# Adaptive-norm block with two-way gated linear attention and sixteen routed experts

A Trainium2 kernel in raw Bass, and a series of changes to it. Each change is traced through the code, then its result is given.

The kernel runs one program per engine, and the five programs are ordered only by semaphores. After modulation, projections, chunked gated linear attention in two directions and pooling, the mixed result goes through an output projection into `x2`, and a router picks rows for 16 experts. For each expert the Pool engine gathers 80 rows into `xg`, the Tensor engine turns them and multiplies them with weights that stream through the ring `raw`, and each weight unit is split into `w_hi` (Scalar engine) and `w_lo` (Vector engine). The down products collect in `bank[2]` and `bank[3]`, the Vector engine scales them into `yrow`, and the Pool engine adds `yrow` into `acc_dram` with an indexed scatter. A last normalization reads `acc_dram` back and writes the two token outputs.

## The inputs

The reference program's inputs, by name, type and shape:

~~~text
x_prompt: float32 [1, 128, 1024]
x_sample: float32 [1, 512, 1024]
state_gla_fwd: float32 [1, 1, 4, 64, 128]
state_gla_bwd: float32 [1, 1, 4, 64, 128]
c: float32 [1, 1024]
c_ctx: float32 [1024]
norm_mix_g: float32 [1, 1024]
w_ada: float32 [1, 1024, 6144]
b_ada: float32 [1, 6144]
w_in: float32 [1, 1024, 2080]
w_a_up_f: float32 [1, 16, 256]
b_a_f: float32 [1, 256]
w_a_up_b: float32 [1, 16, 256]
b_a_b: float32 [1, 256]
gla_norm_g: float32 [1, 128]
w_pool: float32 [1, 4, 128, 128]
pool_scale: float32 [1, 512]
w_out: float32 [1, 1024, 1024]
norm_ffn_g: float32 [1, 1024]
w_router: float32 [1, 1024, 16]
w_e_gate: float32 [1, 16, 1024, 2816]
w_e_up: float32 [1, 16, 1024, 2816]
w_e_down: float32 [1, 16, 2816, 1024]
final_norm_g: float32 [1024]
~~~

## The kernel

This version passes the check below. Parts that the changes do not touch are left out, as marked.

~~~python
from contextlib import ExitStack
import concourse.bass as bass
from concourse import mybir
F32 = mybir.dt.float32
F32R = mybir.dt.float32r
U32 = mybir.dt.uint32
ALU = mybir.AluOpType
ACT = mybir.ActivationFunctionType
AX_X = mybir.AxisListType.X
P = 128
D = 1024
KD = D // P
L_LAT, L_CTX = 512, 128
T_LAT = L_LAT // P
TILES = T_LAT + 1
NTOK = L_LAT + L_CTX
LAT, CTX = 0, 1
HEADS, DK, DV, CHUNK = 4, 64, 128, 64
HP = HEADS // 2
RANK = 16
POOLS = (2, 4, 8, 16)
GRID_W = 64
EXPERTS = 16
FF = 2816
CAP_LAT, CAP_CTX = 2 * L_LAT // EXPERTS, 2 * L_CTX // EXPERTS
SLOTS = CAP_LAT + CAP_CTX
EPS = 1e-6
UNIT = 2048
RING = 11
PRE_RING = 3
SPLIT = 3
GROUP = 256
GROUPS = FF // GROUP
EXP_UNITS = 3 * GROUPS
assert EXP_UNITS % RING == 0 and EXP_UNITS % SPLIT == 0
ADA_FIRST = 4
ADA_BLOCKS = 6 * D // 512
PRE = [("ada", b, kh) for b in range(ADA_FIRST) for kh in range(2)]
WIN_BLOCKS = (0, 512, 1568, 1024)
# ... lines 40 to 45 left out
NPRE = len(PRE)
assert NPRE % PRE_RING == 0 and NPRE % SPLIT == 0
V_C, V_CCTX, V_BADA, V_GMIX, V_GFFN, V_GGLA, V_PSC, V_ROWS = 0, 8, 16, 64, 72, 80, 81, 85
K_ID, K_TRIF, K_TRIB, K_POOL, K_SEL, K_COLS = 0, 128, 256, 384, 384 + 8 * 128, 384 + 8 * 128 + 3 * 128
def expert_units():
    order = [("gate", 0), ("up", 0)]
    for g in range(1, GROUPS):
        order += [("gate", g), ("up", g), ("down", g - 1)]
    return order + [("down", GROUPS - 1)]
UNITS = expert_units()
AT = {u: j for j, u in enumerate(UNITS)}
def state_slot(t, c, direction, start):
    first = (0, 9)[direction] if t < T_LAT else (18, 21)[direction]
    n = (2 * t if t < T_LAT else 0) + c
    return first + (n + (direction == 1) if start else n + (direction == 0))
def build(nc, x_prompt, x_sample, state_fwd, state_bwd, c, c_ctx, norm_mix_g, w_ada, b_ada, w_in,
# ... lines 62 to 65 left out
    with ctx:
        base = (nc.sbuf_base + 63) // 64 * 64
        KB = 1024
        RAW = base
        HT = RAW + PRE_RING * UNIT * 4
        ST = HT + 40 * KB
        SPL = RAW + RING * UNIT * 4
        DR = SPL + 2 * SPLIT * UNIT * 4
        EX = DR + 40 * KB
        def at(name, shape, dt, offset):
            return nc.alloc_sbuf_tensor_at(name, shape, dt, offset=offset)
# ... lines 77 to 80 left out
        def keep(name, shape, dt=F32):
            size = 4
            for n in shape[1:]:
                size *= n
            t = at(name, shape, dt, here[0])
            here[0] += (size + 31) // 32 * 32
            return t
# ... lines 88 to 115 left out
        S = at("S", [P, 24, HP, DV], F32, ST)
# ... lines 117 to 131 left out
        kst = at("kst", [P, 2, 4, P], F32, HT + 36 * KB)
        on = at("on", [P, TILES, HEADS, P], F32, HT + 20 * KB)
        pT = at("pT", [P, 4, NTOK], F32, HT + 30 * KB)
        ojunk = at("ojunk", [P, P], F32, DR)
# ... lines 136 to 167 left out
        def pool_mat(g, s):
            k = K_POOL + (2 * g + s) * P
            return const[:, k:k + P]
        def sel(n, width):
            return const[0:5, K_SEL + n * P:K_SEL + n * P + width]
        bank = [ctx.enter_context(nc.psum_tensor(f"bank{n}", [P, 512], F32)) for n in range(8)]
        def o_bank(t, par):
            b = bank[(0, 1, 2)[t // 2] if par == 0 else (3, 4, 7)[t // 2]]
            return b[:, t % 2 * 256:t % 2 * 256 + 256].rearrange("p (h v) -> p h v", h=HP)
        xs_dram = nc.dram_tensor("xs_dram", (NTOK, D), F32).ap()
        xn2_dram = nc.dram_tensor("xn2_dram", (NTOK, D), F32).ap()
        acc_dram = nc.dram_tensor("acc_dram", (NTOK, D), F32).ap()
        def sem(name):
            return ctx.enter_context(nc.semaphore(name))
        vec_in, const_in, xlat_in, xctx_in, pos_in = map(sem, ("vec_in", "const_in", "xlat_in", "xctx_in", "pos_in"))
        small_in, up_in, state_in, xs_out, x_back, fin_in = map(sem, ("small_in", "up_in", "state_in", "xs_out", "x_back", "fin_in"))
        bias_in = [sem(f"bias_in{n}") for n in range(2)]
        raw_full = [sem(f"raw_full{n}") for n in range(RING)]
        acc_out, xn2_out, xg_in, scattered, fin_n, out_done = map(sem, (
            "acc_out", "xn2_out", "xg_in", "scattered", "fin_n", "out_done"))
        acc_back = [sem(f"acc_back{t}") for t in range(TILES)]
        hi_done, lo_done, unit_used = map(sem, ("hi_done", "lo_done", "unit_used"))
        act_step, dve_step, pool_step = map(sem, ("act_step", "dve_step", "pool_step"))
        cleared, pool_turn = sem("cleared"), sem("pool_turn")
        vecT_ps, vecT_sb, cond_hi, cond_lo = map(sem, ("vecT_ps", "vecT_sb", "cond_hi", "cond_lo"))
        x_pos, x_sq, x_rt, x_norm = map(sem, ("x_pos", "x_sq", "x_rt", "x_norm"))
        mod_row, mod_ps, mod_done = map(sem, ("mod_row", "mod_ps", "mod_done"))
        xT_ps, hl_done, hc_done, h_hi, h_lo = map(sem, ("xT_ps", "hl_done", "hc_done", "h_hi", "h_lo"))
        wza_h, wza_l, za_ps, za_sb = map(sem, ("wza_h", "wza_l", "za_ps", "za_sb"))
        la_ps, la_ln, la_done = map(sem, ("la_ps", "la_ln", "la_done"))
        win_ps, evac_act, evac_dve = map(sem, ("win_ps", "evac_act", "evac_dve"))
        g_s1, g_exp, g_kst, g_attn, g_kstT, g_mask, g_kcopy, g_kv, g_kvs = map(sem, (
            "g_s1", "g_exp", "g_kst", "g_attn", "g_kstT", "g_mask", "g_kcopy", "g_kv", "g_kvs"))
        scan_done, o_ps, o_sq, o_rt, o_n = map(sem, ("scan_done", "o_ps", "o_sq", "o_rt", "o_n"))
        p_ps, p_sb, m_ps, m_hi, m_lo = map(sem, ("p_ps", "p_sb", "m_ps", "m_hi", "m_lo"))
        wo_ps, wo_ev, x2_sq, x2_rt, x2_n = map(sem, ("wo_ps", "wo_ev", "x2_sq", "x2_rt", "x2_n"))
        r_ps, r_lat, r_ctx, r_lg, r_lgs, r_lt, r_sub, r_exp, r_pr, r_prT, r_prs = map(sem, (
            "r_ps", "r_lat", "r_ctx", "r_lg", "r_lgs", "r_lt", "r_sub", "r_exp", "r_pr", "r_prT", "r_prs"))
        topk, idx_ps, idx_sb = map(sem, ("topk", "idx_ps", "idx_sb"))
        xe_ps, xe_mul, xe_mod, xe_h, xe_l = map(sem, ("xe_ps", "xe_mul", "xe_mod", "xe_h", "xe_l"))
        silu_done, hid_done, hidT_ps, hidT_h, hidT_l, y_done, gate_set = map(sem, (
            "silu_done", "hid_done", "hidT_ps", "hidT_h", "hidT_l", "y_done", "gate_set"))
        y_free = sem("y_free")
        f_sq, f_rt, f_done = map(sem, ("f_sq", "f_rt", "f_done"))
        def rows(ap):
            return ap.rearrange("(k p) n -> p k n", p=P)
        def pre_source(n):
            kind, b, kh = PRE[n]
            if kind == "ada":
                w, c0 = w_ada[0], b * 512
            elif kind == "win":
                w, c0 = w_in[0], WIN_BLOCKS[b]
            else:
                w, c0 = w_out[0], b * 512
            return rows(w[kh * 512:(kh + 1) * 512, c0:c0 + 512])
        def expert_source(e, kind, g):
            cols = slice(g * GROUP, (g + 1) * GROUP)
            if kind == "down":
                return rows(w_e_down[0, e, cols, :])
            w = w_e_gate if kind == "gate" else w_e_up
            return rows(w[0, e, :, cols])
        def raw_need(j, i):
            before = NPRE // PRE_RING if j % RING < PRE_RING else 0
            return 16 * (before + j // RING + 1) + i * (16 * (EXP_UNITS // RING))
        def unit(j, i):
            return NPRE + j + i * EXP_UNITS
        def tile_rows(dram, s):
            lo, hi = (0, L_LAT) if s == LAT else (L_LAT, NTOK)
            return dram[lo:hi, :].rearrange("(t p) d -> p t d", p=P)
        block = ctx.enter_context(nc.Block())
        @block.sync
        def _(sp):
            def load(dst, src, done):
                sp.dma_start(dst, src).then_inc(done, 16)
            for row, v, n in ((V_C, c[0], KD), (V_CCTX, c_ctx, KD), (V_BADA, b_ada[0], 48),
                              (V_GMIX, norm_mix_g[0], KD), (V_GFFN, norm_ffn_g[0], KD),
                              (V_GGLA, gla_norm_g[0], 1), (V_PSC, pool_scale[0], 4)):
                load(vecs[row:row + n, :], v.rearrange("(k p) -> k p", p=P), vec_in)
            load(const[:, :], consts, const_in)
            load(x_all[:, 0:T_LAT, :], x_sample[0].rearrange("(t p) d -> p t d", p=P), xlat_in)
            load(x_all[:, T_LAT, :], x_prompt[0], xctx_in)
            load(pos_sb[:, :, :], pos.rearrange("(t p) d -> p t d", p=P), pos_in)
            for n in range(NPRE):
                if n >= PRE_RING:
                    sp.wait_ge(lo_done, n - PRE_RING + 1)
                load(raw[:, n % PRE_RING, :].rearrange("p (k n) -> p k n", k=4), pre_source(n),
                     raw_full[n % PRE_RING])
                if n == 2:
                    load(wza[:, :, :], rows(w_in[0, :, 1536:1568]), small_in)
                    load(wpool[:, :, :], w_pool[0].rearrange("g c d -> c g d"), small_in)
                    load(wrt[:, :, :], rows(w_router[0]), small_in)
                if n == WOUT0 - 1:
                    sp.wait_ge(o_ps, TILES)
                    sp.wait_ge(state_in, 16 * 8)
                    load(x2[:, 0:T_LAT, :], tile_rows(xs_dram, LAT), x_back)
                    load(x2[:, T_LAT, :], x_prompt[0], x_back)
            def expert_load(j, e):
                kind, g = UNITS[j]
                parts = 8 if kind != "down" else 2
                load(raw[:, j % RING, :].rearrange("p (k n) -> p k n", k=parts),
                     expert_source(e, kind, g), raw_full[j % RING])
            for j in range(EXP_UNITS):
                if j < PRE_RING:
                    sp.wait_ge(lo_done, NPRE - PRE_RING + j + 1)
                elif j == PRE_RING:
                    sp.wait_ge(m_lo, 16)
                elif j == 8:
                    sp.wait_ge(x2_n, TILES)
                    sp.wait_ge(acc_out, 32)
                elif j >= RING:
                    sp.wait_ge(lo_done, unit(j - RING, 0) + 1)
                expert_load(j, 0)
            with sp.Fori(1, EXPERTS) as i:
                for j in range(EXP_UNITS):
                    sp.wait_ge(lo_done, unit(j - RING, i) + 1)
                    expert_load(j, i)
            sp.wait_ge(lo_done, unit(0, EXPERTS))
            sp.dma_start(fin_g[:, :], final_norm_g.unsqueeze(0).broadcast_to([P, D])).then_inc(fin_in, 16)
            sp.wait_ge(scattered, 16 * EXPERTS)
            for t in range(TILES):
                load(acc_sb[:, t, :], acc_dram[t * P:(t + 1) * P, :], acc_back[t])
            for t in range(TILES):
                sp.wait_ge(f_done, t + 1)
                dst = y_sample[0, t * P:(t + 1) * P, :] if t < T_LAT else y_prompt[0]
                load(dst, acc_sb[:, t, :], out_done)
            sp.wait_ge(out_done, 16 * TILES)
        @block.gpsimd
        def _(pool):
            n = [0]
            def step(ins):
                n[0] += 1
                ins.then_inc(pool_step, 1)
                pool.wait_ge(pool_step, n[0])
# ... lines 301 to 313 left out
            def bias_row(b):
                if b >= 2:
                    pool.wait_ge(mod_ps, b - 1)
                pool.dma_start(modrow[4:5, b % 2, :], b_ada[0:1, b * 512:(b + 1) * 512]).then_inc(bias_in[b % 2], 16)
# ... lines 318 to 323 left out
            for direction, st in ((0, state_fwd), (1, state_bwd)):
                t, ch = (0, 0) if direction == 0 else (T_LAT - 1, 1)
                slot = state_slot(t, ch, direction, True)
                for hp in range(HP):
                    pool.dma_start(S[:, slot, hp, :], st[0, 0, 2 * hp:2 * hp + 2].rearrange("a d v -> (a d) v")).then_inc(state_in, 16)
                slot = state_slot(T_LAT, 0 if direction == 0 else 1, direction, True)
                nc.gpsimd.memset(S[:, slot, :, :], 0.0).then_inc(cleared, 1)
            for b in range(ADA_FIRST, ADA_BLOCKS):
                bias_row(b)
                if b == ADA_FIRST + 1:
                    pool.wait_ge(scan_done, 1)
                    for direction, out in ((0, out_fwd), (1, out_bwd)):
                        slot = state_slot(T_LAT, 1 if direction == 0 else 0, direction, False)
                        for hp in range(HP):
                            pool.dma_start(out[0, 0, 2 * hp:2 * hp + 2].rearrange("a d v -> (a d) v"), S[:, slot, hp, :]).then_inc(state_in, 16)
            pool.wait_ge(wo_ev, 2 * TILES)
# ... lines 340 to 342 left out
            pool.dma_start(tile_rows(xn2_dram, LAT), xn2[:, 0:T_LAT, :]).then_inc(xn2_out, 16)
            pool.dma_start(xn2_dram[L_LAT:NTOK, :], xn2[:, T_LAT, :]).then_inc(xn2_out, 16)
            pool.wait_ge(xn2_out, 32)
            def gather(e, k):
                step(nc.gpsimd.tensor_copy(idx_g[:, :], idxT[:, e]))
                nc.gpsimd.indirect_dma_start(
                    out=xg[:, :], out_offset=None, in_=xn2_dram[:, :],
                    in_offset=bass.IndirectOffsetOnAxis(ap=idx_g[:, 0:1], axis=0)).then_inc(xg_in, 16)
            pool.wait_ge(idx_sb, 2)
            gather(slice(0, 1), 0)
            steps0 = n[0]
            def rows_of(i, last):
                if not last:
                    pool.wait_ge(xe_ps, 2 * i + 2)
                    pool.wait_ge(xg_in, 16 * i + 16)
                    nc.gpsimd.tensor_copy(idx_g[:, :], idxT[:, bass.ds(i + 1, 1)]).then_inc(pool_step, 1)
                    pool.wait_ge(pool_step, 2 * i + steps0 + 1)
                    pool.sem_inc(pool_turn, 1)
                    nc.gpsimd.indirect_dma_start(
                        out=xg[:, :], out_offset=None, in_=xn2_dram[:, :],
                        in_offset=bass.IndirectOffsetOnAxis(ap=idx_g[:, 0:1], axis=0)).then_inc(xg_in, 16)
                nc.gpsimd.tensor_copy(idx_s[:, :], idxT[:, bass.ds(i, 1)]).then_inc(pool_step, 1)
                pool.wait_ge(pool_step, 2 * i + steps0 + (1 if last else 2))
                pool.wait_ge(y_done, 2 * i + 4)
                pool.sem_inc(pool_turn, 1)
                nc.gpsimd.indirect_dma_start(
                    out=acc_dram[:, :], out_offset=bass.IndirectOffsetOnAxis(ap=idx_s[:, 0:1], axis=0),
                    in_=yrow[:, :], in_offset=None,
                    compute_op=ALU.add).then_inc(scattered, 16)
                pool.wait_ge(scattered, 16 * i + 16)
                pool.sem_inc(y_free, 1)
            pool.wait_ge(acc_out, 32)
            pool.sem_inc(y_free, 1)
            with pool.Fori(0, EXPERTS - 1) as i:
                rows_of(i, False)
            rows_of(EXPERTS - 1, True)
        @block.scalar
        def _(act):
            n = [0]
            def step(ins):
                n[0] += 1
                ins.then_inc(act_step, 1)
                act.wait_ge(act_step, n[0])
            def high(u):
                act.wait_ge(raw_full[u % PRE_RING], 16 * (u // PRE_RING + 1))
                if u >= SPLIT:
                    act.wait_ge(unit_used, u - SPLIT + 1)
                nc.scalar.copy(w_hi[:, u % SPLIT, :], raw[:, u % PRE_RING, :]).then_inc(hi_done, 1)
            act.wait_ge(vecT_ps, 1)
            nc.scalar.copy(vecT[:, :], bank[7][:, 0:V_ROWS]).then_inc(vecT_sb, 1)
            act.wait_ge(vecT_sb, 1)
            step(nc.scalar.activation(silu_c[:, :], vecT[:, 0:16], ACT.Silu))
            act.wait_ge(cleared, 5)
            nc.scalar.copy(cond[:, :, 0:2], silu_c[:, :].rearrange("p (s k) -> p k s", s=2)).then_inc(cond_hi, 1)
            high(0)
            high(1)
            high(2)
            for t in range(TILES):
# ... lines 401 to 405 left out
                act.wait_ge(x_sq, t + 1)
            nc.scalar.activation(rstd[:, 0:TILES], ss[:, 0:TILES], ACT.Sqrt, bias=eps[:, :], scale=1.0 / D).then_inc(x_rt, 1)
            def mod_rows(b):
                act.wait_ge(unit_used, (2 * b + 2) if b < ADA_FIRST else ADA0 + 2 * (b - ADA_FIRST) + 2)
                if b >= 2:
                    act.wait_ge(mod_ps, b - 1)
                nc.scalar.copy(modrow[0:4, b % 2, :], bank[5 + b % 2][0:4, :]).then_inc(mod_row, 1)
# ... lines 413 to 419 left out
            def h_lat(k):
                act.wait_ge(xT_ps, k + 1)
                if k == 0:
                    act.wait_ge(mod_done, ADA_FIRST + 1)
                if k >= 2:
                    act.wait_ge(h_lo, k - 1)
                nc.scalar.activation(htmp[:, k % 2, 0:L_LAT], bank[2 * (k % 2)][:, :], ACT.Identity,
                                     bias=modT[:, k, LAT:LAT + 1], scale=scaleA[:, k, LAT:LAT + 1]).then_inc(hl_done, 1)
# ... lines 428 to 453 left out
            def gla_exp(t):
                act.wait_ge(g_s1, t + 1)
                if t >= 2:
                    act.wait_ge(g_mask, t - 1)
                bT = bank[t % 2][:, :].rearrange("p (c t) -> p c t", c=4)
                nc.scalar.activation(eb[:, t % 2], bT, ACT.Exp, scale=1.0 / 16).then_inc(g_exp, 1)
                nc.scalar.activation(enb[:, t % 2], bT, ACT.Exp, scale=-1.0 / 16).then_inc(g_exp, 1)
            gla_exp(0)
            for t in range(TILES):
# ... lines 463 to 471 left out
                for ch in range(2):
                    act.wait_ge(g_kv, 2 * t + ch + 1)
                    kv = bank[7 - ch][:, :].rearrange("p (a h v) -> p a h v", a=2, h=HP)
                    for direction in range(2):
                        slot = state_slot(t, ch, direction, False)
                        nc.scalar.copy(S[:, slot], kv[:, direction]).then_inc(g_kvs, 1)
            for t in range(TILES):
                act.wait_ge(o_ps, min(t | 1, TILES - 1) + 1)
                for h in range(HEADS):
                    nc.scalar.activation(ojunk[:, :], o_bank(t, h % 2)[:, h // 2, :], ACT.Square,
                                         accum_out=ss[:, t * HEADS + h:t * HEADS + h + 1]).then_inc(o_sq, 1)
                    act.wait_ge(o_sq, t * HEADS + h + 1)
            nc.scalar.activation(rstd[:, :], ss[:, :], ACT.Sqrt, bias=eps[:, :], scale=1.0 / DV).then_inc(o_rt, 1)
            for b in range(ADA_FIRST, ADA_BLOCKS):
                u = ADA0 + 2 * (b - ADA_FIRST)
# ... lines 487 to 504 left out
            for t in range(TILES):
                act.wait_ge(wo_ev, TILES + t + 1)
                nc.scalar.activation(junk2[:, :], x2[:, t, :], ACT.Square, accum_out=ss[:, t:t + 1]).then_inc(x2_sq, 1)
                act.wait_ge(x2_sq, t + 1)
            nc.scalar.activation(rstd[:, 0:TILES], ss[:, 0:TILES], ACT.Sqrt, bias=eps[:, :], scale=1.0 / D).then_inc(x2_rt, 1)
            for k in range(KD):
                act.wait_ge(r_ps, k + 1)
# ... lines 512 to 517 left out
            def high_of(j, i):
                act.wait_ge(raw_full[j % RING], raw_need(j, i))
                act.wait_ge(unit_used, unit(j - SPLIT, i) + 1)
                nc.scalar.copy(w_hi[:, j % SPLIT, :], raw[:, j % RING, :]).then_inc(hi_done, 1)
            def rows_high(i):
                act.wait_ge(xe_mod, 2 * i + 2)
                nc.scalar.copy(xe_hi[:, :, :], xem[:, :, :]).then_inc(xe_h, 1)
            def silu(g, i):
                act.wait_ge(unit_used, unit(AT["up", g], i) + 1)
                nc.scalar.activation(sg[:, g % 2, :], bank[g % 2][0:SLOTS, 0:GROUP], ACT.Silu).then_inc(silu_done, 1)
            def hidden_high(g, i):
                act.wait_ge(hidT_ps, i * GROUPS + g + 1)
                nc.scalar.copy(hT2_hi[:, g % 2], bank[4 + g % 2][:, 0:2 * SLOTS].rearrange("p (c s) -> p c s", c=2)).then_inc(hidT_h, 1)
# ... lines 531 to 558 left out
            for t in range(TILES):
                act.wait_ge(acc_back[t], 16)
                nc.scalar.activation(fjunk[:, :], acc_sb[:, t, :], ACT.Square, accum_out=ss[:, t:t + 1]).then_inc(f_sq, 1)
                act.wait_ge(f_sq, t + 1)
                nc.scalar.activation(rstd[:, t:t + 1], ss[:, t:t + 1], ACT.Sqrt, bias=eps[:, :], scale=1.0 / D).then_inc(f_rt, 1)
        @block.vector
        def _(dve):
            n = [0]
            def step(ins):
                n[0] += 1
                ins.then_inc(dve_step, 1)
                dve.wait_ge(dve_step, n[0])
            def low(u):
                dve.wait_ge(hi_done, u + 1)
                nc.vector.tensor_tensor(w_lo[:, u % SPLIT, :], raw[:, u % PRE_RING, :], w_hi[:, u % SPLIT, :], ALU.subtract).then_inc(lo_done, 1)
# ... lines 574 to 583 left out
            for t in range(TILES):
                nc.vector.tensor_scalar(xn[:, t, :], x_all[:, t, :], rstd[:, t:t + 1], None, ALU.mult).then_inc(x_norm, 1)
            def mod_columns(b):
                dve.wait_ge(mod_ps, b + 1)
                q = bank[7][:, 32 * (b % 2):32 * (b % 2) + 20].rearrange("p (j r) -> p j r", j=4)
                bias = vecT[:, V_BADA + 4 * b:V_BADA + 4 * b + 4].unsqueeze(2).broadcast_to([P, 4, 2])
                step(nc.vector.tensor_tensor(modP[:, :, :], q[:, :, 0:2], bias, ALU.add))
                nc.vector.tensor_tensor(modT[:, 4 * b:4 * b + 4, :], modP[:, :, :], q[:, :, 2:4], ALU.add).then_inc(mod_done, 1)
# ... lines 592 to 596 left out
            dve.wait_ge(mod_done, ADA_FIRST)
            gm = vecT[:, V_GMIX:V_GMIX + KD].unsqueeze(2).broadcast_to([P, KD, 2])
            nc.vector.scalar_tensor_tensor(out=scaleA[:, :, :], in0=modT[:, 8:16, :], scalar=1.0, in1=gm, op0=ALU.add, op1=ALU.mult).then_inc(mod_done, 1)
            dve.wait_ge(mod_done, ADA_FIRST + 1)
            dve.wait_ge(wza_h, 1)
            nc.vector.tensor_tensor(wza_lo[:, :, 0:2 * RANK], wza[:, :, :], wza_hi[:, :, 0:2 * RANK], ALU.subtract).then_inc(wza_l, 1)
            def h_ctx(k):
                dve.wait_ge(xT_ps, k + 1)
                if k >= 2:
                    dve.wait_ge(h_lo, k - 1)
                nc.vector.tensor_scalar(htmp[:, k % 2, L_LAT:NTOK], bank[2 * (k % 2) + 1][:, 0:P], scaleA[:, k, CTX:CTX + 1],
                                        modT[:, k, CTX:CTX + 1], ALU.mult, ALU.add).then_inc(hc_done, 1)
            h_ctx(0)
            for k in range(KD):
# ... lines 611 to 628 left out
            def gla_decays(t):
                s = t % 2
                qk = bank[2 + s][:, :].rearrange("p (a h t) -> p a h t", a=2, h=HP)
                dve.wait_ge(g_exp, 2 * t + 2)
                if t >= 2:
# ... lines 634 to 639 left out
                for a in range(2):
                    end = ebs[:, a].rearrange("p h (c t) -> p h c t", c=2)[:, :, :, CHUNK - 1 if a == 0 else 0]
                    step(nc.vector.tensor_copy(dec[:, t, a], end))
                    step(nc.vector.scalar_tensor_tensor(out=qds[:, a], in0=qk[:, 0], scalar=DK ** -0.5, in1=ebs[:, a], op0=ALU.mult, op1=ALU.mult))
                    step(nc.vector.tensor_tensor(kis[:, a], qk[:, 1], ens[:, a], ALU.mult))
                for a in range(2):
                    ins = nc.vector.tensor_tensor(kss[:, a].rearrange("p h (c t) -> p (h c) t", c=2),
                                                  kis[:, a].rearrange("p h (c t) -> p (h c) t", c=2),
                                                  dec[:, t, a].rearrange("p h c -> p (h c)").unsqueeze(2).broadcast_to([P, 4, CHUNK]), ALU.mult)
                    if a == 0:
                        step(ins)
# ... lines 651 to 654 left out
            for t in range(TILES):
                if t + 1 < TILES:
                    gla_decays(t + 1)
                dve.wait_ge(g_attn, t + 1)
                masks = const[:, K_TRIF:K_TRIF + 2 * P].rearrange("p (a t) -> p a t", a=2).unsqueeze(2).broadcast_to([P, 2, HP, P])
                for par in range(2):
                    scratch = (enb, kint)[par][:, t % 2].rearrange("p (a h) t -> p a h t", a=2)
                    step(nc.vector.tensor_tensor(scratch, bank[4 + par][:, :].rearrange("p (a h t) -> p a h t", a=2, h=HP), masks, ALU.mult))
                    ins = nc.vector.tensor_tensor(attn[:, t].rearrange("p (h q) t -> p h q t", q=2)[:, :, par], scratch[:, 0], scratch[:, 1], ALU.add)
                    if par == 0:
                        step(ins)
                    else:
# ... lines 667 to 669 left out
            dve.wait_ge(cleared, 7)
            def scan(t, ch, direction, signal=None):
                a, b = state_slot(t, ch, direction, True), state_slot(t, ch, direction, False)
                for hp in range(HP):
                    ins = nc.vector.scalar_tensor_tensor(out=S[:, b, hp, :], in0=S[:, a, hp, :], scalar=dec[:, t, direction, hp, ch:ch + 1],
                                                         in1=S[:, b, hp, :], op0=ALU.mult, op1=ALU.add)
                    if signal is not None and hp == HP - 1:
                        ins.then_inc(signal, 1)
                    else:
                        step(ins)
            chunks = [(t, ch) for t in range(T_LAT) for ch in range(2)]
            for f, b in zip(chunks[:-1], reversed(chunks[1:])):
                scan(*f, 0)
                scan(*b, 1)
            scan(T_LAT, 0, 0)
            scan(T_LAT, 1, 1)
            scan(T_LAT, 1, 0)
            scan(T_LAT, 0, 1, scan_done)
            dve.wait_ge(o_rt, 1)
            step(nc.vector.reciprocal(rstd[:, :], rstd[:, :]))
            for t in range(TILES):
                dve.wait_ge(evac_act, 9 + t + 1)
                for par in range(2):
                    r = rstd[:, t * HEADS:(t + 1) * HEADS].rearrange("p (h q) -> p h q", q=2)[:, :, par].unsqueeze(2).broadcast_to([P, HP, DV])
                    step(nc.vector.tensor_tensor(on[:, t].rearrange("p (h q) v -> p h q v", q=2)[:, :, par], o_bank(t, par), r, ALU.mult))
                nc.vector.tensor_tensor(on[:, t], on[:, t], proj[:, t, 3, :].rearrange("p (h v) -> p h v", h=HEADS), ALU.mult).then_inc(o_n, 1)
            for b in range(ADA_FIRST, ADA_BLOCKS):
                u = ADA0 + 2 * (b - ADA_FIRST)
                low(u + 3)
                which, half = divmod(b, 2)
                if which == 2:
                    dve.wait_ge(mod_ps, b + 1)
                    step(nc.vector.tensor_copy(gate_a[:, LAT, half * 512:half * 512 + 512], bank[7][:, :]))
                    nc.vector.tensor_copy(gate_a[:, CTX, half * 512:half * 512 + 512], bank[0][:, :]).then_inc(mod_done, 1)
                elif which == 5:
                    dve.wait_ge(mod_ps, b + 1)
                    nc.vector.tensor_copy(gate_f[:, half * 512:half * 512 + 512], bank[7][0:SLOTS, :]).then_inc(mod_done, 1)
                else:
                    mod_columns(b)
                low(u + 4)
            dve.wait_ge(mod_done, ADA_BLOCKS + 1)
            gf = vecT[:, V_GFFN:V_GFFN + KD].unsqueeze(2).broadcast_to([P, KD, 2])
            nc.vector.scalar_tensor_tensor(out=scaleF[:, :, :], in0=modT[:, 32:40, :], scalar=1.0, in1=gf, op0=ALU.add, op1=ALU.mult).then_inc(mod_done, 1)
            for m in range(2 * HEADS):
                h = m % HEADS
                scale = vecT[:, V_GGLA:V_GGLA + 1] if m < HEADS else vecT[:, V_PSC + h:V_PSC + h + 1]
                dve.wait_ge(m_hi, m + 1 + (4 if m >= HEADS else 0))
                nc.vector.scalar_tensor_tensor(out=mix[:, 0:T_LAT, 1, m, :], in0=bank[5 + m % 2][:, :].rearrange("p (t n) -> p t n", t=T_LAT),
                                               scalar=scale, in1=mix[:, 0:T_LAT, 0, m, :], op0=ALU.mult, op1=ALU.subtract).then_inc(m_lo, 1)
                if h == HEADS - 1:
                    dve.wait_ge(m_hi, m + 1 + HEADS + (4 if m >= HEADS else 0))
                    for q in range(HEADS):
                        col = vecT[:, V_GGLA:V_GGLA + 1] if m < HEADS else vecT[:, V_PSC + q:V_PSC + q + 1]
                        nc.vector.scalar_tensor_tensor(out=mix[:, T_LAT, 1, m - 3 + q, :], in0=bank[7][:, q * P:(q + 1) * P],
                                                       scalar=col, in1=mix[:, T_LAT, 0, m - 3 + q, :], op0=ALU.mult, op1=ALU.subtract).then_inc(m_lo, 1)
            for u in range(WOUT0 + 3, NPRE):
                low(u)
            dve.wait_ge(x_back, 32)
            for half in range(2):
                cols = slice(half * 512, half * 512 + 512)
                for t in range(TILES):
                    if t < TILES - 1:
                        dve.wait_ge(wo_ps, half * (TILES - 1) + t + 1)
                    else:
                        dve.wait_ge(unit_used, WOUT0 + 2 * half + 2)
                    step(nc.vector.tensor_tensor(wtmp[:, :], bank[t][:, :], gate_a[:, CTX if t == T_LAT else LAT, cols], ALU.mult))
                    nc.vector.tensor_tensor(x2[:, t, cols], x2[:, t, cols], wtmp[:, :], ALU.add).then_inc(wo_ev, 1)
                    dve.wait_ge(wo_ev, half * TILES + t + 1)
            dve.wait_ge(x2_rt, 1)
            step(nc.vector.reciprocal(rstd[:, 0:TILES], rstd[:, 0:TILES]))
            for t in range(TILES):
                nc.vector.tensor_scalar(xn2[:, t, :], x2[:, t, :], rstd[:, t:t + 1], None, ALU.mult).then_inc(x2_n, 1)
            dve.wait_ge(mod_done, ADA_BLOCKS + 2)
            for k in range(KD):
# ... lines 744 to 746 left out
                nc.vector.tensor_scalar(h2[:, k % 2, L_LAT:NTOK], bank[2 * (k % 2) + 1][:, 0:P], scaleF[:, k, CTX:CTX + 1],
                                        modT[:, 24 + k, CTX:CTX + 1], ALU.mult, ALU.add).then_inc(r_ctx, 1)
            dve.wait_ge(r_lg, KD)
            nc.vector.tensor_copy(lgT[:, 0:L_LAT], bank[5][0:EXPERTS, :]).then_inc(r_lgs, 1)
# ... lines 751 to 754 left out
            step(nc.vector.reduce_max(prm[:, :], lg, AX_X))
            nc.vector.tensor_tensor(pr[:, :, :], lg, prm[:, :].unsqueeze(2).broadcast_to(wide), ALU.subtract).then_inc(r_sub, 1)
            dve.wait_ge(r_exp, 1)
            step(nc.vector.reduce_sum(prs[:, :], pr[:, :, :], AX_X))
            step(nc.vector.reciprocal(prs[:, :], prs[:, :]))
            nc.vector.tensor_tensor(pr[:, :, :], pr[:, :, :], prs[:, :].unsqueeze(2).broadcast_to(wide), ALU.mult).then_inc(r_pr, 1)
            dve.wait_ge(r_prT, 1)
            step(nc.vector.tensor_copy(prT[:, 0:L_LAT], bank[0][0:EXPERTS, :]))
# ... lines 763 to 775 left out
            def low_of(j, i):
                dve.wait_ge(hi_done, unit(j, i) + 1)
                nc.vector.tensor_tensor(w_lo[:, j % SPLIT, :], raw[:, j % RING, :], w_hi[:, j % SPLIT, :], ALU.subtract).then_inc(lo_done, 1)
            def modulate(i):
                for q in range(2):
                    dve.wait_ge(xe_ps, 2 * i + q + 1)
                    ps = bank[6 + q][:, 0:4 * SLOTS].rearrange("p (k s) -> p k s", k=4)
                    for s, lo, hi in ((LAT, 0, CAP_LAT), (CTX, CAP_LAT, SLOTS)):
                        nc.vector.tensor_tensor(xem[:, 4 * q:4 * q + 4, lo:hi], ps[:, :, lo:hi],
                                                scaleF[:, 4 * q:4 * q + 4, s].unsqueeze(2).broadcast_to([P, 4, hi - lo]), ALU.mult).then_inc(xe_mul, 1)
                dve.wait_ge(xe_mul, 4 * i + 4)
                for s, lo, hi in ((LAT, 0, CAP_LAT), (CTX, CAP_LAT, SLOTS)):
                    nc.vector.tensor_tensor(xem[:, :, lo:hi], xem[:, :, lo:hi],
                                            modT[:, 24:32, s].unsqueeze(2).broadcast_to([P, KD, hi - lo]), ALU.add).then_inc(xe_mod, 1)
            def rows_low(i):
                dve.wait_ge(xe_h, i + 1)
                nc.vector.tensor_tensor(xe_lo[:, :, :], xem[:, :, :], xe_hi[:, :, :], ALU.subtract).then_inc(xe_l, 1)
            def hidden(g, i):
                dve.wait_ge(silu_done, i * GROUPS + g + 1)
                nc.vector.tensor_tensor(hid[:, g % 2, :], sg[:, g % 2, :], bank[g % 2][0:SLOTS, GROUP:2 * GROUP], ALU.mult).then_inc(hid_done, 1)
            def hidden_low(g, i):
                dve.wait_ge(hidT_h, i * GROUPS + g + 1)
                nc.vector.tensor_tensor(hT2_lo[:, g % 2], bank[4 + g % 2][:, 0:2 * SLOTS].rearrange("p (c s) -> p c s", c=2),
                                        hT2_hi[:, g % 2], ALU.subtract).then_inc(hidT_l, 1)
            def expert(i, last):
# ... lines 801 to 803 left out
                low_of(4, i)
                hidden(0, i)
                for g in range(1, GROUPS):
                    if g > 1:
                        low_of(3 * g + 1, i)
                    if 3 * g + 2 < EXP_UNITS:
                        low_of(3 * g + 2, i)
                    hidden_low(g - 1, i)
                    if 3 * g + 3 < EXP_UNITS:
                        low_of(3 * g + 3, i)
                    hidden(g, i)
                    if g == 7 and not last:
                        modulate(i + 1)
                if not last:
                    rows_low(i + 1)
                hidden_low(GROUPS - 1, i)
                if not last:
                    low_of(0, i + 1)
                    low_of(1, i + 1)
                dve.wait_ge(unit_used, unit(0, i + 1))
                dve.wait_ge(gate_set, i + 1)
                dve.wait_ge(y_free, i + 1)
                for half in range(2):
                    cols = slice(half * 512, half * 512 + 512)
                    nc.vector.scalar_tensor_tensor(out=yrow[:, cols], in0=bank[2 + half][0:SLOTS, :], scalar=gate_cur[:, :],
                                                   in1=gate_f[:, cols], op0=ALU.mult, op1=ALU.mult).then_inc(y_done, 1)
                dve.wait_ge(y_done, 2 * i + 4)
            dve.sem_inc(y_done, 2)
            modulate(0)
            rows_low(0)
            low_of(0, 0)
            low_of(1, 0)
            dve.wait_ge(xn2_out, 32)
            with dve.Fori(0, EXPERTS - 1) as i:
                expert(i, False)
            expert(EXPERTS - 1, True)
            dve.wait_ge(fin_in, 16)
            for t in range(TILES):
                dve.wait_ge(f_rt, t + 1)
                step(nc.vector.reciprocal(rstd[:, t:t + 1], rstd[:, t:t + 1]))
                nc.vector.scalar_tensor_tensor(out=acc_sb[:, t, :], in0=acc_sb[:, t, :], scalar=rstd[:, t:t + 1], in1=fin_g[:, :],
                                               op0=ALU.mult, op1=ALU.mult).then_inc(f_done, 1)
        @block.tensor
        def _(pe):
            def product(out, xh, xl, wh, wl, first, last):
                nc.tensor.matmul(out, xh, wh, start=first, stop=False)
                nc.tensor.matmul(out, xh, wl, start=False, stop=False)
                return nc.tensor.matmul(out, xl, wh, start=False, stop=last)
            def split_ready(u):
                pe.wait_ge(hi_done, u + 1)
                pe.wait_ge(lo_done, u + 1)
            def parts(u, k):
                a = (u % SPLIT)
                return [w[:, a, :].rearrange("p (k n) -> p k n", k=k) for w in (w_hi, w_lo)]
# ... lines 858 to 862 left out
            def ada(b, u0):
                out = bank[5 + b % 2][:, :]
                if b >= 2:
                    pe.wait_ge(mod_row, b - 1)
                for kh in range(2):
                    split_ready(u0 + kh)
                    wh, wl = parts(u0 + kh, 4)
                    for k in range(4):
                        x = cond[:, 4 * kh + k, :]
                        nc.tensor.matmul(out, x, wh[:, k, :], start=kh + k == 0, stop=False)
                        last = nc.tensor.matmul(out, x, wl[:, k, :], start=False, stop=kh + k == 4)
                    last.then_inc(unit_used, 1)
# ... lines 875 to 1025 left out
            for m in range(2 * HEADS):
# ... lines 1027 to 1031 left out
                if m < HEADS:
                    for t in range(TILES):
                        dst = bank[5 + m % 2][:, t * P:(t + 1) * P] if t < T_LAT else bank[7][:, h * P:(h + 1) * P]
                        last = nc.tensor.transpose(dst, on[:, t, h, :], ident)
                else:
                    nc.tensor.matmul(bank[5 + m % 2][:, :], wpool[:, h, :], pT[:, h, 0:L_LAT], start=True, stop=True)
# ... lines 1038 to 1085 left out
            def turn_rows(i):
                pe.wait_ge(xg_in, 16 * i + 16)
                for q in range(2):
                    for k in range(4):
                        last = nc.tensor.transpose(bank[6 + q][:, k * SLOTS:(k + 1) * SLOTS], xg[:, (4 * q + k) * P:(4 * q + k + 1) * P],
                                                   ident[0:SLOTS, 0:SLOTS])
                    last.then_inc(xe_ps, 1)
            def into(kind, g, i):
                j = AT[kind, g]
                pe.wait_ge(hi_done, unit(j, i) + 1)
                pe.wait_ge(lo_done, unit(j, i) + 1)
                wh, wl = parts(j, KD)
                out = bank[g % 2][0:SLOTS, 0:GROUP] if kind == "gate" else bank[g % 2][0:SLOTS, GROUP:2 * GROUP]
                for k in range(KD):
                    last = product(out, xe_hi[:, k, :], xe_lo[:, k, :], wh[:, k, :], wl[:, k, :], k == 0, k == KD - 1)
                last.then_inc(unit_used, 1)
            def turn_hidden(g, i):
                pe.wait_ge(hid_done, i * GROUPS + g + 1)
                for q in range(2):
                    last = nc.tensor.transpose(bank[4 + g % 2][:, q * SLOTS:(q + 1) * SLOTS], hid[:, g % 2, q * P:(q + 1) * P],
                                               ident[0:SLOTS, 0:SLOTS])
                last.then_inc(hidT_ps, 1)
            def down(g, i):
                j = AT["down", g]
                pe.wait_ge(hi_done, unit(j, i) + 1)
                pe.wait_ge(lo_done, unit(j, i) + 1)
                pe.wait_ge(hidT_l, i * GROUPS + g + 1)
                if g == 0:
                    pe.wait_ge(y_done, 2 * i + 2)
                wh, wl = parts(j, 2)
                for q in range(2):
                    for half in range(2):
                        cols = slice(half * 512, half * 512 + 512)
                        last = product(bank[2 + half][0:SLOTS, :], hT2_hi[:, g % 2, q, :], hT2_lo[:, g % 2, q, :], wh[:, q, cols], wl[:, q, cols],
                                       g == 0 and q == 0, g == GROUPS - 1 and q == 1)
                last.then_inc(unit_used, 1)
            def expert(i, last):
                pe.wait_ge(xe_l, i + 1)
                into("gate", 0, i)
                into("up", 0, i)
                for g in range(1, GROUPS):
                    into("gate", g, i)
                    turn_hidden(g - 1, i)
                    into("up", g, i)
                    down(g - 1, i)
                    if g == 6 and not last:
                        turn_rows(i + 1)
                turn_hidden(GROUPS - 1, i)
                down(GROUPS - 1, i)
            turn_rows(0)
# ... lines 1136 to 1138 left out
_INS = ["x_prompt", "x_sample", "state_gla_fwd", "state_gla_bwd", "c", "c_ctx", "norm_mix_g", "w_ada", "b_ada", "w_in",
        "w_a_up_f", "b_a_f", "w_a_up_b", "b_a_b", "gla_norm_g", "w_pool", "pool_scale", "w_out", "norm_ffn_g",
        "w_router", "w_e_gate", "w_e_up", "w_e_down", "final_norm_g"]
_OUTS = [(1, L_CTX, D), (1, L_LAT, D), (1, 1, HEADS, DK, DV), (1, 1, HEADS, DK, DV)]
def shape_constants():
# ... lines 1144 to 1165 left out
    col = np.tile(np.arange(GRID_W), rows_n).astype(np.float32)
# ... lines 1167 to 1171 left out
def kernel(**inputs):
# ... lines 1173 to 1178 left out
    for name, a in [(name, np.ascontiguousarray(inputs[name])) for name in _INS] + [("consts", k), ("pos", pos)]:
        arrays[f"in_{name}"] = a
        args.append(nc.dram_tensor(f"in_{name}", a.shape, F32, kind="ExternalInput").ap())
    for i, shape in enumerate(_OUTS):
        args.append(nc.dram_tensor(f"out_{i}", shape, F32, kind="ExternalOutput").ap())
# ... lines 1184 to 1187 left out
~~~

## The check

Each version is built for the chip and then run in the instruction-level simulator with its race detector on. The run must end, and the outputs must be finite and agree with the reference within bounds. A version can fail by a data race (a PSUM bank conflict among them), a semaphore race, a deadlock, NaN or inf, wrong values, a read of memory that it has not written, or a refusal by the build. The simulator fills memory that was never written with NaN and refuses most reads of bytes that still belong to an earlier tile.

## Change 1, to the kernel above

~~~diff
--- before.py
+++ after.py
@@ -361,9 +361,10 @@
                     nc.gpsimd.indirect_dma_start(
                         out=xg[:, :], out_offset=None, in_=xn2_dram[:, :],
                         in_offset=bass.IndirectOffsetOnAxis(ap=idx_g[:, 0:1], axis=0)).then_inc(xg_in, 16)
+                pool.wait_ge(scattered, 16 * i)
                 nc.gpsimd.tensor_copy(idx_s[:, :], idxT[:, bass.ds(i, 1)]).then_inc(pool_step, 1)
                 pool.wait_ge(pool_step, 2 * i + steps0 + (1 if last else 2))
-                pool.wait_ge(y_done, 2 * i + 4)
+                pool.wait_ge(y_done, 2 * i + 2)
                 pool.sem_inc(pool_turn, 1)
                 nc.gpsimd.indirect_dma_start(
                     out=acc_dram[:, :], out_offset=bass.IndirectOffsetOnAxis(ap=idx_s[:, 0:1], axis=0),
~~~

The change makes `rows_of` wait for `scattered` at `16 * i` before copying into `idx_s`, and lowers its wait on `y_done` before the scatter from `2 * i + 4` to `2 * i + 2`. Two things are to be checked: whether `idx_s` is rewritten only after the previous scatter has finished with it, and whether `y_done` at `2 * i + 2` means both halves of `yrow` for expert `i` are written.

In `rows_of`, the scatter of expert `i - 1` is followed by `pool.wait_ge(scattered, 16 * i + 16)`, which for that expert asks for 16 times `i`. The Pool engine has therefore passed this value when it meets `pool.wait_ge(scattered, 16 * i)`. The copy into `idx_s` comes after the previous scatter has landed, so this place holds.

`y_done` is raised by `dve.sem_inc(y_done, 2)` before `modulate(0)`, and then once by each of the two writes of `yrow`. It stands at `2 * i + 2` before expert `i` writes and at `2 * i + 4` afterwards. For `i` = 0 the lowered wait asks for 2, which is there before any write.

The Pool engine's other waits for expert 0, on `acc_out`, `xe_ps`, `xg_in` and its own `pool_step`, concern earlier copies and the gathered input. The Vector engine must still wait for `unit_used` at `unit(0, 1)`, which takes all 33 units of expert 0. The first scatter therefore reads `yrow` while neither half has been written, and the check refuses that read.

Verdict: it reads memory that it has not written, or goes out of bounds.

Result: the version read memory that it had not written, or went out of bounds.

~~~text
RuntimeError: Attempt to read data for sbuf tensor yrow_111 (id: 68) accessed memory that's potentially conflicting with
  - xn2_100 (line 76, 
~~~

## Change 2, to the kernel above

~~~diff
--- before.py
+++ after.py
@@ -207,7 +207,6 @@
         xe_ps, xe_mul, xe_mod, xe_h, xe_l = map(sem, ("xe_ps", "xe_mul", "xe_mod", "xe_h", "xe_l"))
         silu_done, hid_done, hidT_ps, hidT_h, hidT_l, y_done, gate_set = map(sem, (
             "silu_done", "hid_done", "hidT_ps", "hidT_h", "hidT_l", "y_done", "gate_set"))
-        y_free = sem("y_free")
         f_sq, f_rt, f_done = map(sem, ("f_sq", "f_rt", "f_done"))
         def rows(ap):
             return ap.rearrange("(k p) n -> p k n", p=P)
@@ -361,21 +360,20 @@
                     nc.gpsimd.indirect_dma_start(
                         out=xg[:, :], out_offset=None, in_=xn2_dram[:, :],
                         in_offset=bass.IndirectOffsetOnAxis(ap=idx_g[:, 0:1], axis=0)).then_inc(xg_in, 16)
+                pool.wait_ge(scattered, 16 * i)
                 nc.gpsimd.tensor_copy(idx_s[:, :], idxT[:, bass.ds(i, 1)]).then_inc(pool_step, 1)
                 pool.wait_ge(pool_step, 2 * i + steps0 + (1 if last else 2))
-                pool.wait_ge(y_done, 2 * i + 4)
+                pool.wait_ge(y_done, 2 * i + 2)
                 pool.sem_inc(pool_turn, 1)
                 nc.gpsimd.indirect_dma_start(
                     out=acc_dram[:, :], out_offset=bass.IndirectOffsetOnAxis(ap=idx_s[:, 0:1], axis=0),
                     in_=yrow[:, :], in_offset=None,
                     compute_op=ALU.add).then_inc(scattered, 16)
-                pool.wait_ge(scattered, 16 * i + 16)
-                pool.sem_inc(y_free, 1)
             pool.wait_ge(acc_out, 32)
-            pool.sem_inc(y_free, 1)
             with pool.Fori(0, EXPERTS - 1) as i:
                 rows_of(i, False)
             rows_of(EXPERTS - 1, True)
+            pool.wait_ge(scattered, 16 * EXPERTS)
         @block.scalar
         def _(act):
             n = [0]
@@ -822,13 +820,12 @@
                     low_of(1, i + 1)
                 dve.wait_ge(unit_used, unit(0, i + 1))
                 dve.wait_ge(gate_set, i + 1)
-                dve.wait_ge(y_free, i + 1)
+                dve.wait_ge(scattered, 16 * i)
                 for half in range(2):
                     cols = slice(half * 512, half * 512 + 512)
                     nc.vector.scalar_tensor_tensor(out=yrow[:, cols], in0=bank[2 + half][0:SLOTS, :], scalar=gate_cur[:, :],
                                                    in1=gate_f[:, cols], op0=ALU.mult, op1=ALU.mult).then_inc(y_done, 1)
-                dve.wait_ge(y_done, 2 * i + 4)
-            dve.sem_inc(y_done, 2)
+                dve.wait_ge(y_done, 2 * i + 2)
             modulate(0)
             rows_low(0)
             low_of(0, 0)
@@ -1111,7 +1108,7 @@
                 pe.wait_ge(lo_done, unit(j, i) + 1)
                 pe.wait_ge(hidT_l, i * GROUPS + g + 1)
                 if g == 0:
-                    pe.wait_ge(y_done, 2 * i + 2)
+                    pe.wait_ge(y_done, 2 * i)
                 wh, wl = parts(j, 2)
                 for q in range(2):
                     for half in range(2):
~~~

The change removes `y_free`, lets the Vector engine wait on `scattered` directly, drops the initial `y_done` increment and lowers the `y_done` waits by two. Two things are to be checked: whether `y_done` at `2 * i` in `down` means the previous expert's sums in `bank[2]` and `bank[3]` have been read, and whether `scattered` at `16 * i` orders each rewrite of `yrow` after the scatter that reads it.

`y_done` now starts at 0 and rises by two per expert, once for each instruction that reads `bank[2 + half]` into `yrow`. At `2 * i` both reads of expert `i - 1` have completed, and `down` waits for this before its first product. For `i` = 0 the wait is empty; the dropped increment stood before `modulate(0)`, and `pe.wait_ge(xe_l, i + 1)` already needs the later `rows_low(0)`.

The Pool engine issues scatter `i` after `y_done` reaches `2 * i + 2`, so both halves are written. It waits for `scattered` at `16 * i` before it rewrites `idx_s`, so one scatter is in flight at a time and 16 counts mean one finished scatter. The Vector engine's wait at `16 * i` therefore covers every scatter that reads the old `yrow`.

For expert 0 that wait is empty too. `unit_used` at `unit(0, 1)` includes unit 8, whose load stands behind `sp.wait_ge(acc_out, 32)`. Scatter `i - 1` waits for expert `i - 1`'s writes, for the rows gathered and turned up to that expert and for earlier scatters, none of which needs expert `i`'s writes, so no circle forms.

Verdict: it passes the check.

Result: the version passed the check.

## Change 3, on top of change 2

~~~diff
--- before.py
+++ after.py
@@ -1108,7 +1108,7 @@
                 pe.wait_ge(lo_done, unit(j, i) + 1)
                 pe.wait_ge(hidT_l, i * GROUPS + g + 1)
                 if g == 0:
-                    pe.wait_ge(y_done, 2 * i)
+                    pe.wait_ge(y_done, 2 * i + 2)
                 wh, wl = parts(j, 2)
                 for q in range(2):
                     for half in range(2):
~~~

The change raises the wait on `y_done` in `down`, made when `g == 0`, from `2 * i` to `2 * i + 2`. Two things are to be checked: whether `bank[2]` and `bank[3]` are overwritten only after the previous expert's sums have been read into `yrow`, and whether `y_done` can reach `2 * i + 2` without the products that `down` issues after this wait for expert `i`.

In the version it starts from, `y_done` starts at 0 and rises by two when an expert's two writes of `yrow` complete. At `2 * i` the sums of expert `i - 1` have been read. The new value `2 * i + 2` is larger, so it also keeps `bank[2]` and `bank[3]` from being overwritten early.

For expert 0 the wait in `down(0, 0)` now asks for 2. Those two counts come from the `yrow` writes of expert 0 itself, behind `dve.wait_ge(unit_used, unit(0, i + 1))`, which is `NPRE + 33`. When the Tensor engine reaches this wait it has issued gate 0, up 0, gate 1 and up 1, so `unit_used` stops at `NPRE + 4`.

`high_of(7, 0)` needs `unit_used` at `NPRE + 5`, the count that `down(0, 0)` would give. `hi_done` therefore stops at `NPRE + 7`, and the Vector engine stands in `low_of(7, 0)`, which needs `NPRE + 8`. It never gets to `yrow`, so `y_done` stays 0 and the Tensor engine waits for its own later product.

Verdict: it deadlocks.

Result: the version deadlocked.

~~~text
DeadlockException: Deadlock detected!
simulate(): machine quiescent with 31 timeline(s) still parked — deadlock:
  core 0 I-1158: parked on SemWait { wait: SyncWait { sync_type: semaphore, id: 137, ant_name: Some("unit_used"), wait_mode: sem_ge_reg, wait_value: None, wait_reg: Some("Activation_tmp_1155") }, receive_overhead_ns: 8 }
  core 0 I-1161: parked on DeviceAcquire { device: Engine { engine: Activation, component: WAIT_STAGE }, role: OTHER, parts: DeviceParts { mask: 65535, mode: 0 } }
  core 0 I-2224: parked on SemWait { wait: SyncWait { sync_type: semaphore, id: 135, ant_name: Some("hi_done"), wait_mode: sem_ge_reg, wait_value: None, wait_reg: Some("DVE_tmp_2221") }, receive_overhead_ns: 7 }
[cut]
~~~

## Change 4, on top of change 2

~~~diff
--- before.py
+++ after.py
@@ -373,7 +373,6 @@
             with pool.Fori(0, EXPERTS - 1) as i:
                 rows_of(i, False)
             rows_of(EXPERTS - 1, True)
-            pool.wait_ge(scattered, 16 * EXPERTS)
         @block.scalar
         def _(act):
             n = [0]
~~~

The change removes the wait for `scattered` at `16 * EXPERTS` with which the Pool engine's program ended. Two things are to be checked: whether every read of `acc_dram` into `acc_sb` is still ordered after the last scatter, and whether nothing rewrites `yrow` or `idx_s` while that scatter may still be reading them.

The loads from `acc_dram` into `acc_sb` are issued by the sync engine, behind its own `sp.wait_ge(scattered, 16 * EXPERTS)`. That is 256, and 16 scatters give 16 each. `rows_of` waits for `scattered` at `16 * i` before scatter `i`, so the scatters run one at a time and 256 is reached only when the last one has landed. The removed line stood on the Pool engine and did not order these loads.

A wait holds back only what follows it in its own engine's program, and `rows_of(EXPERTS - 1, True)` is the last work the Pool engine has. `idx_s` is copied once per expert, before that expert's scatter, and expert 15's copy is the last. `yrow` is written by the Vector engine in `expert`; its last call, `expert(EXPERTS - 1, True)`, makes the writes that the last scatter waits for through `y_done` at 32.

The run's end is covered as well. The sync engine finishes on `out_done`, whose stores follow `f_done`, the `acc_back` loads and therefore `scattered` at 256.

Verdict: it passes the check.

Result: the version passed the check.

## Change 5, on top of change 2

~~~diff
--- before.py
+++ after.py
@@ -686,10 +686,9 @@
             dve.wait_ge(o_rt, 1)
             step(nc.vector.reciprocal(rstd[:, :], rstd[:, :]))
             for t in range(TILES):
+                r = rstd[:, t * HEADS:(t + 1) * HEADS].unsqueeze(2).broadcast_to([P, HEADS, DV])
                 dve.wait_ge(evac_act, 9 + t + 1)
-                for par in range(2):
-                    r = rstd[:, t * HEADS:(t + 1) * HEADS].rearrange("p (h q) -> p h q", q=2)[:, :, par].unsqueeze(2).broadcast_to([P, HP, DV])
-                    step(nc.vector.tensor_tensor(on[:, t].rearrange("p (h q) v -> p h q v", q=2)[:, :, par], o_bank(t, par), r, ALU.mult))
+                step(nc.vector.tensor_tensor(on[:, t], bank[t][:, :].rearrange("p (h v) -> p h v", h=HEADS), r, ALU.mult))
                 nc.vector.tensor_tensor(on[:, t], on[:, t], proj[:, t, 3, :].rearrange("p (h v) -> p h v", h=HEADS), ALU.mult).then_inc(o_n, 1)
             for b in range(ADA_FIRST, ADA_BLOCKS):
                 u = ADA0 + 2 * (b - ADA_FIRST)
~~~

The change replaces the two per-parity multiplications into `on[:, t]`, which read `o_bank(t, par)`, by one multiplication over all four heads that reads `bank[t]`. Two things are to be checked: whether `bank[t]` holds the four heads of tile `t` in the order that `on[:, t]` expects, and whether `r` gives each head its own column of `rstd`.

`o_bank` gives the layout. Parity 0 takes `bank[(0, 1, 2)[t // 2]]`, parity 1 takes `(3, 4, 7)[t // 2]`, and each tile fills 256 columns from `t % 2 * 256`, two heads of 128. The Scalar engine's squares read head `h` from `o_bank(t, h % 2)[:, h // 2, :]`. So `bank[0]` holds heads 0 and 2 of tile 0, then heads 0 and 2 of tile 1.

The new line reads `bank[t]` as four heads of tile `t`. For `t` = 0, head 0 is right, head 1 receives head 2, and heads 2 and 3 receive tile 1's heads 0 and 2. Tile 1 reads `bank[1]`, which holds tiles 2 and 3. Tile 3 reads `bank[3]`, the odd heads of tiles 0 and 1.

`r` takes columns `t * HEADS` to `t * HEADS + 3` of `rstd`, and the squares were stored at `t * HEADS + h`. Each head slot gets its own column, but, except for head 0 of tile 0, the data beside it is not that head and tile's own. `on[:, t, h, :]` is then transposed for the mixing, so the wrong rows enter both token outputs.

Verdict: it gives wrong values.

Result: the version gave wrong values.

~~~text
output 0 (1, 128, 1024): relative error 1.394e+00 (under 2e-2 is asked for); farthest at (0, 23, 643): -24.434669494628906 for 18.676485061645508
output 1 (1, 512, 1024): relative error 1.327e+00 (under 2e-2 is asked for); farthest at (0, 449, 10): -25.99871826171875 for 16.07840919494629
output 2 (1, 1, 4, 64, 128): relative error 6.081e-06 (under 2e-2 is asked for); farthest at (0, 0, 3, 24, 107): -24.032508850097656 for -24.032777786254883
output 3 (1, 1, 4, 64, 128): relative error 8.367e-06 (under 2e-2 is asked for); farthest at (0, 0, 2, 49, 17): -19.242900848388672 for -19.24323081970215
~~~
